# A change to a kernel

A Trainium2 kernel in Tile for eight cores. Each change is traced through the code before it is run; then its result is given, and at the end why.

## The reference

~~~python
import jax, jax.numpy as jnp
from jax import lax
import numpy as np
D_MODEL = 1024
BATCH = 1
SEQ = 512
DEPTH = 2
N_HEADS = 8
N_KV_HEADS = 2
HEAD_DIM = 64
GQA_GROUP = N_HEADS // N_KV_HEADS
ATTN_WIDTH = N_HEADS * HEAD_DIM
KV_WIDTH = N_KV_HEADS * HEAD_DIM
WINDOW = 128
BLOCK = 128
ROPE_THETA = 500000.0
ROT_DIM = HEAD_DIM // 4
POOL_SIZES = (2, 4, 8, 16)
POOL_WIDTH = D_MODEL // 2
POOL_GROUP = POOL_WIDTH // len(POOL_SIZES)
N_BRANCHES = 2
IN_WIDTH = ATTN_WIDTH + 2 * KV_WIDTH + POOL_WIDTH + N_BRANCHES * D_MODEL
D_FF = 2816
EPS = 1e-6
kernel_name = "hybrid_swa_pool_macaron_encoder"
def rms_norm(x, g):
    x32 = x.astype(jnp.float32)
    y = x32 * lax.rsqrt(jnp.mean(x32 * x32, axis=-1, keepdims=True) + EPS)
    return (y * g.astype(jnp.float32)).astype(x.dtype)
def swiglu(u, w1, w3, w2):
    return (jax.nn.silu(u @ w1) * (u @ w3)) @ w2
def rope_tables(s):
    inv_freq = 1.0 / (ROPE_THETA ** (jnp.arange(0, ROT_DIM, 2, dtype=jnp.float32) / ROT_DIM))
    ang = jnp.arange(s, dtype=jnp.float32)[:, None] * inv_freq[None, :]
    return jnp.cos(ang), jnp.sin(ang)
def partial_rope(t, cos, sin):
    half = ROT_DIM // 2
    t32 = t.astype(jnp.float32)
    t1 = t32[..., :half]
    t2 = t32[..., half:ROT_DIM]
    c = cos[None, :, None, :]
    s = sin[None, :, None, :]
    rot = jnp.concatenate([t1 * c - t2 * s, t2 * c + t1 * s, t32[..., ROT_DIM:]], axis=-1)
    return rot.astype(t.dtype)
def banded_blocks(t):
    b, s = t.shape[0], t.shape[1]
    nb = s // BLOCK
    tp = jnp.pad(t, ((0, 0), (BLOCK, BLOCK), (0, 0), (0, 0)))
    parts = [tp[:, i * BLOCK:i * BLOCK + s].reshape(b, nb, BLOCK, t.shape[2], t.shape[3]) for i in range(3)]
    return jnp.concatenate(parts, axis=2)
def windowed_gqa(q, k, v, sink):
    b, s = q.shape[0], q.shape[1]
    nb = s // BLOCK
    qb = q.reshape(b, nb, BLOCK, N_KV_HEADS, GQA_GROUP, HEAD_DIM)
    kb = banded_blocks(k)
    vb = banded_blocks(v)
    scores = jnp.einsum('bnqhgd,bnkhd->bhgnqk', qb, kb).astype(jnp.float32) * (HEAD_DIM ** -0.5)
    blk = jnp.arange(nb)[:, None, None]
    qpos = blk * BLOCK + jnp.arange(BLOCK)[None, :, None]
    kpos = blk * BLOCK - BLOCK + jnp.arange(3 * BLOCK)[None, None, :]
    valid = (jnp.abs(qpos - kpos) <= WINDOW) & (kpos >= 0) & (kpos < s)
    scores = jnp.where(valid, scores, -1e30)
    sink_logit = jnp.broadcast_to(
        sink.astype(jnp.float32).reshape(1, N_KV_HEADS, GQA_GROUP, 1, 1, 1), scores.shape[:-1] + (1,))
    probs = jax.nn.softmax(jnp.concatenate([scores, sink_logit], axis=-1), axis=-1)[..., :-1]
    out = jnp.einsum('bhgnqk,bnkhd->bnqhgd', probs.astype(v.dtype), vb)
    return out.reshape(b, s, ATTN_WIDTH)
def multiscale_pool(p, pool_w, pool_scale):
    b, s, _ = p.shape
    p32 = p.astype(jnp.float32)
    cs = jnp.concatenate([jnp.zeros((b, 1, POOL_WIDTH), jnp.float32), jnp.cumsum(p32, axis=1)], axis=1)
    t = jnp.arange(s)
    outs = []
    for gi, w in enumerate(POOL_SIZES):
        sl = slice(gi * POOL_GROUP, (gi + 1) * POOL_GROUP)
        lo = jnp.clip(t - w // 2, 0, s)
        hi = jnp.clip(t + w // 2, 0, s)
        cnt = (hi - lo).astype(jnp.float32)[None, :, None]
        csg = cs[..., sl]
        mean = (jnp.take(csg, hi, axis=1) - jnp.take(csg, lo, axis=1)) / cnt
        outs.append(mean - p32[..., sl])
    pooled = jnp.stack(outs, axis=2).astype(p.dtype)
    mixed = jnp.einsum('bsgc,gcd->bsgd', pooled, pool_w).reshape(b, s, POOL_WIDTH)
    return mixed * pool_scale
def token_mixer(u, w_in, b_gate, attn_sink, pool_w, pool_scale, w_br_attn, w_br_pool, w_out, cos, sin):
    b, s, _ = u.shape
    proj = u @ w_in
    splits = np.cumsum([ATTN_WIDTH, KV_WIDTH, KV_WIDTH, POOL_WIDTH, D_MODEL]).tolist()
    q, k, v, p, ga, gb = jnp.split(proj, splits, axis=-1)
    q = partial_rope(q.reshape(b, s, N_HEADS, HEAD_DIM), cos, sin)
    k = partial_rope(k.reshape(b, s, N_KV_HEADS, HEAD_DIM), cos, sin)
    v = v.reshape(b, s, N_KV_HEADS, HEAD_DIM)
    y_attn = windowed_gqa(q, k, v, attn_sink) @ w_br_attn
    y_pool = multiscale_pool(p, pool_w, pool_scale) @ w_br_pool
    gate_a = jax.nn.sigmoid(ga + b_gate[:D_MODEL])
    gate_b = jax.nn.sigmoid(gb + b_gate[D_MODEL:])
    return (gate_a * y_attn + gate_b * y_pool) @ w_out
def _w(key, shape, fan_in):
    return jax.random.normal(key, shape, jnp.float32) * (fan_in ** -0.5)
def _gain(key, shape):
    return 1.0 + 0.05 * jax.random.normal(key, shape, jnp.float32)
def setup_float32(seed: int = 0) -> dict:
    key = jax.random.key(0)
    ks = jax.random.split(key, 22)
    L = DEPTH
    return {
        "x": jax.random.normal(ks[0], (BATCH, SEQ, D_MODEL), jnp.float32),
        "ffn1_norm": _gain(ks[1], (L, D_MODEL)),
        "ffn1_w1": _w(ks[2], (L, D_MODEL, D_FF), D_MODEL),
        "ffn1_w3": _w(ks[3], (L, D_MODEL, D_FF), D_MODEL),
        "ffn1_w2": _w(ks[4], (L, D_FF, D_MODEL), D_FF),
        "mix_norm": _gain(ks[5], (L, D_MODEL)),
        "w_in": _w(ks[6], (L, D_MODEL, IN_WIDTH), D_MODEL),
        "b_gate": 0.02 * jax.random.normal(ks[7], (L, N_BRANCHES * D_MODEL), jnp.float32),
        "attn_sink": 0.5 * jax.random.normal(ks[8], (L, N_HEADS), jnp.float32),
        "pool_w": _w(ks[9], (L, len(POOL_SIZES), POOL_GROUP, POOL_GROUP), POOL_GROUP),
        "pool_scale": _gain(ks[10], (L, POOL_WIDTH)),
        "w_branch_attn": _w(ks[11], (L, ATTN_WIDTH, D_MODEL), ATTN_WIDTH),
        "w_branch_pool": _w(ks[12], (L, POOL_WIDTH, D_MODEL), POOL_WIDTH),
        "w_out": _w(ks[13], (L, D_MODEL, D_MODEL), D_MODEL),
        "ffn2_norm": _gain(ks[14], (L, D_MODEL)),
        "ffn2_w1": _w(ks[15], (L, D_MODEL, D_FF), D_MODEL),
        "ffn2_w3": _w(ks[16], (L, D_MODEL, D_FF), D_MODEL),
        "ffn2_w2": _w(ks[17], (L, D_FF, D_MODEL), D_FF),
        "final_norm": _gain(ks[18], (D_MODEL,)),
    }
def reference_float32(x, ffn1_norm, ffn1_w1, ffn1_w3, ffn1_w2, mix_norm, w_in, b_gate, attn_sink, pool_w,
              pool_scale, w_branch_attn, w_branch_pool, w_out, ffn2_norm, ffn2_w1, ffn2_w3, ffn2_w2,
              final_norm):
    cos, sin = rope_tables(x.shape[1])
    h = x
    for l in range(DEPTH):
        h = h + 0.5 * swiglu(rms_norm(h, ffn1_norm[l]), ffn1_w1[l], ffn1_w3[l], ffn1_w2[l])
        h = h + token_mixer(rms_norm(h, mix_norm[l]), w_in[l], b_gate[l], attn_sink[l], pool_w[l],
                            pool_scale[l], w_branch_attn[l], w_branch_pool[l], w_out[l], cos, sin)
        h = h + 0.5 * swiglu(rms_norm(h, ffn2_norm[l]), ffn2_w1[l], ffn2_w3[l], ffn2_w2[l])
    return rms_norm(h, final_norm)
_drawn_inputs = setup_float32
def setup_float32(seed=0):
    import zlib
    import numpy as np
    out = dict(_drawn_inputs(seed))
    spreads = {}
    factors = {'b_gate': 8.0, 'attn_sink': 25.66}
    for name, (base, spread) in spreads.items():
        noise = np.random.default_rng([zlib.crc32(name.encode()), seed]).standard_normal(out[name].shape)
        drawn = base * np.exp(spread * noise) if base else spread * noise
        out[name] = __import__('jax').numpy.asarray(drawn.astype(out[name].dtype))
    for name, factor in factors.items():
        out[name] = (out[name] * factor).astype(out[name].dtype)
    return out
def setup_inputs():
    return {k: jnp.asarray(v).astype(jnp.bfloat16) for k, v in setup_float32(0).items()}
def reference(**inputs):
    out = reference_float32(**{k: v.astype(jnp.float32) for k, v in inputs.items()})
    return jax.tree.map(lambda v: v.astype(jnp.bfloat16), out)
~~~

## The kernel

This version passes the check below. Parts that the changes do not touch are left out, as marked.

~~~python
import math
import ml_dtypes
import numpy as np
import concourse.bass as bass
import concourse.tile as tile
from concourse import mybir
BF = mybir.dt.bfloat16
F32 = mybir.dt.float32
ACT = mybir.ActivationFunctionType
ALU = mybir.AluOpType
AX = mybir.AxisListType
GROUPS = [list(range(8))]
ALL = ("core_a", "core_b", "hbm")
D = 1024
S = 512
T = 128
NQ = 4
HID = 352
KC = 8
EPS = 1e-6
# ... lines 21 to 43 left out
    sc = 64 ** -0.5
# ... lines 45 to 70 left out
class Bank:
    def __init__(self):
        self.idx = None
        self.tile = None
# ... lines 75 to 78 left out
        self.eng, self.cost, self.fn, self.key, self.lat = eng, cost, fn, key, lat
        self.deps = [d for d in deps if d is not None]
        self.alloc, self.free, self.tab, self.release, self.kind, self.dma = alloc, free, tab, release, kind, dma
# ... lines 82 to 87 left out
    def add(self, eng, cost, fn, deps=(), key=0.0, lat=None, alloc=(), free=(), tab=None, release=0.0, kind=None,
            dma=0.0, name=""):
        t = Task(eng, cost, fn, deps, key, LAT[eng] if lat is None else lat, alloc, free, tab, release, kind, dma, name)
        self.tasks.append(t)
        return t
# ... lines 93 to 202 left out
        order.sort(key=lambda t: t.start)
        return order
def kernel(tc, ins, outs):
# ... lines 206 to 213 left out
    sc = Sched()
    PE, DVE, AC, POOL, SP = "PE", "DVE", "ACT", "POOL", "SP"
    MM = 0.066
    def v(n, f=1.0):
        return 0.068 + n / 960.0 / f
    def a(n):
        return 0.052 + n / 1200.0
# ... lines 221 to 225 left out
    ):
        def bank(b, dt=F32):
            b.tile = pp.tile([128, 512 if dt == F32 else 1024], dt, tag=f"bank{b.idx}", name=f"bank{b.idx}")
            return b.tile
        W, WT, ld = {}, {}, {}
        regs = {}
        def pid():
            if "pid" not in regs:
                regs["pid"] = nc.sync.partition_id()
            return regs["pid"]
        nload = [0]
        def load(name, fn, cost, tile_=None, gated=False, eng="SP"):
            k = nload[0]
            nload[0] += 1
            deps = []
            if gated:
                deps = [sc.add(DVE, 0.03, lambda: nc.vector.memset(tile_, 0.0), key=-500, release=20.0 + nload[0], name="hold")]
            ld[name] = sc.add(eng, 0.57 if eng == SP else 0.1, fn, deps=deps, key=k if eng == SP else k - 5000, kind="load", dma=cost, name="ld " + str(name))
        def dma(dst, src, eng=None):
            return lambda: (eng or nc.sync).dma_start(out=dst(), in_=src())
        own = lambda: bass.ds(pid() * 128, 128)
        x_sb = [io.tile([128, D], BF, tag=f"part{t}", name=f"x{t}") for t in range(4)]
        cst_sb = cp.tile([128, 512], BF, name="cst_sb")
        vec = cp.tile([32, 128], BF, name="vec")
        xo_sb = cp.tile([128, 4, 128], BF, name="xo_sb")
# ... lines 251 to 256 stand in the diff
        for n, l in FF:
            for h in range(2):
                w13 = wp.tile([128, 4, 2, HID], BF, name=f"{n}w13_{l}{h}")
                W[n, "w13", l, h] = w13
                W[n, "w1", l, h], W[n, "w3", l, h] = w13[:, :, 0, :], w13[:, :, 1, :]
            for h in range(3):
                W[n, "w2", l, h] = wp.tile([128, D], BF, name=f"{n}w2_{l}{h}")
        for l in range(2):
            W["win", l] = wp.tile([128, KC, 512], BF, name=f"win_{l}")
            W["wba", l] = wp.tile([128, 4, 128], BF, name=f"wba_{l}")
            W["wpc", l] = wp.tile([128, 4, 128], BF, name=f"wpc_{l}")
            W["wbp", l] = wp.tile([128, 4, 128], BF, name=f"wbp_{l}")
            W["pw", l] = wp.tile([128, 4, 128], BF, name=f"pw_{l}")
            W["wo", l] = wp.tile([128, KC, 128], BF, name=f"wo_{l}")
        def load_x(t):
            load(("x", t), dma(lambda: x_sb[t][:], lambda: ins["x"][0, t * 128:(t + 1) * 128, :]), 0.73)
        def load_up(n, l, gated=True, mid=None):
            if not gated:
                for i, (w, h) in enumerate([("w1", 0), ("w1", 2), ("w3", 0), ("w3", 2)]):
                    if i == 2 and mid:
                        mid()
                    src = ins[f"{n}_{w}"][l].rearrange("(r p) f -> p r f", p=128)
# ... lines 279 to 282 left out
            for h in range(4):
                for w in ("w1", "w3"):
                    src = ins[f"{n}_{w}"][l].rearrange("(r p) f -> p r f", p=128)
                    tt = W[n, w, l, h // 2][:, 2 * (h % 2):2 * (h % 2) + 2, :]
                    load((n, w, l, h), dma(lambda tt=tt: tt, lambda src=src, h=h: src[:, 2 * h:2 * h + 2, :]), 0.53, tt[0:1, 0, 0:1], gated)
        def load_down(n, l, gated=True):
            src = ins[f"{n}_w2"][l]
# ... lines 290 to 294 left out
        def load_win(l, which, gated=True):
            src = ins["w_in"][l].rearrange("(r p) f -> p r f", p=128)
# ... lines 297 to 306 left out
        def load_br(l, gated=True):
# ... lines 308 to 310 left out
                     ("wo", dma(lambda: W["wo", l][:], lambda: ins["w_out"][l].rearrange("(p j) f -> p j f", j=8)), W["wo", l][0:1, 0, 0:1], .73)]
            for n, fn, tt, c in items:
                load((n, l), fn, c, tt, gated)
        load(("vec", 0), dma(lambda: vec[0:8, :], lambda: ins["ffn1_norm"][0, :].rearrange("(r p) -> r p", p=128), nc.scalar), 0.02, eng=AC)
        load("id", dma(lambda: cst_sb[:, 0:128], lambda: cst_d[:, 0:128]), 0.19)
        load_x(0)
        load_up("ffn1", 0, False, mid=lambda: load_x(1))
        load_x(2)
        load_down("ffn1", 0, False)
        load_x(3)
        load("cst", dma(lambda: cst_sb[:, 128:512], lambda: cst_d[:, 128:512]), 0.37)
        load("xo", dma(lambda: xo_sb[:], lambda: ins["x"][0].rearrange("(t p) d -> p t d", p=128)[:, :, own()]), 0.73)
        load(("vec", 1), dma(lambda: vec[8:9, :], lambda: ins["ffn1_norm"][1:2, own()]), 0.02)
        load(("vec", 2), dma(lambda: vec[9:11, :], lambda: ins["mix_norm"][:, own()]), 0.02)
        load(("vec", 3), dma(lambda: vec[11:13, :], lambda: ins["ffn2_norm"][:, own()]), 0.02)
        load(("vec", 4), dma(lambda: vec[13:14, :], lambda: ins["final_norm"][own()].unsqueeze(0)), 0.02)
        load(("vec", 5), dma(lambda: vec[14:18, :], lambda: ins["b_gate"].rearrange("l (a x) -> (l a) x", a=2)[:, own()]), 0.02)
        load(("vec", 6), dma(lambda: vec[18:26, :], lambda: ins["pool_scale"].rearrange("l (g d) -> (l g) d", d=128)), 0.02)
# ... lines 329 to 334 stand in the diff
        load_up("ffn2", 0)
        load_down("ffn2", 0)
        load_up("ffn1", 1)
        load_down("ffn1", 1)
        load_win(1, ["q", "k", "v", "p", "ga", "gb"])
        load_br(1)
        load_up("ffn2", 1)
        load_down("ffn2", 1)
        ones = cp.tile([128, 128], BF, name="ones")
        vcol = cp.tile([128, 32], F32, name="vcol")
        hbias = cp.tile([128, 4], F32, name="hbias")
        h_own = [cp.tile([128, T], F32, name=f"h_own{q}") for q in range(NQ)]
        u = [cp.tile([128, KC, T + 2], BF, name=f"u{q}") for q in range(NQ)]
        rx = [cp.tile([128, KC, T], BF, name=f"rx{q}") for q in range(NQ)]
        r1 = [cp.tile([128, KC, T], BF, name=f"r1{q}") for q in range(NQ)]
        nc.vector.memset(vec[:], 0.0)
        nc.vector.memset(ones[:], 1.0)
        zeros = cp.tile([128, 128], BF, name="zeros")
# ... lines 353 to 372 left out
        def vt(lo, hi, key, deps):
            b = Bank()
            t1 = sc.add(PE, 0.06, lambda: nc.tensor.transpose(bank(b, BF)[:, 0:32], vec[:], ident[0:32, 0:32]), deps + [ld["id"]], key, alloc=[b], name="vt")
# ... lines 376 to 381 left out
        hres = [None] * NQ
        hb_bank = Bank()
        def x_own():
            tp = bank(hb_bank, BF)
# ... lines 386 to 388 left out
        for q in range(NQ):
            hres[q] = sc.add(DVE, v(128), lambda q=q: nc.vector.tensor_scalar(h_own[q][:], hb_bank.tile[:, q * 128:(q + 1) * 128], 2.0, None, ALU.mult),
                             [txo], 60, free=[hb_bank] if q == NQ - 1 else [], name="hres")
        def rstd(q, key, st, deps, need32, row=True, need2=False):
            def pow_():
                if row:
                    st["rs"] = io.tile([128, 1], BF, tag=f"rs{q}b", name="rs")
                    nc.gpsimd.tensor_tensor(st["rs"][:], st["ss"][:, 1:2], mhalf[:, 0:1], op=ALU.pow)
            def pow32_():
                st["rs32"] = io.tile([128, 1], F32, tag=f"rs{q}f", name="rs32")
                nc.gpsimd.tensor_tensor(st["rs32"][:], st["ss"][:, 1:2], mhalf[:, 0:1], op=ALU.pow)
            def pow2_():
                st["rs2"] = io.tile([128, 2], F32, tag=f"rs{q}t", name="rs2")
                nc.gpsimd.tensor_tensor(st["rs2"][:], st["ss"][:], mhalf[:], op=ALU.pow)
            out_ = {}
            t7 = None
            if row:
                t7 = sc.add(POOL, 0.51, pow_, deps, key, name="pow")
# ... lines 407 to 413 stand in the diff
                def row_():
                    st["row"] = io.tile([128, T], F32, tag=f"row{q}", name="row")
                    nc.scalar.copy(st["row"][:], b2.tile[:, 0:T])
                out_["row"] = sc.add(AC, a(128), row_, [t8], key - 1000, free=[b2], name="row")
            return out_
        ready = [None] * NQ
        for q in range(NQ):
            key = 0 + q * 10
            st = {}
            def sq_(q=q, st=st):
                junk = io.tile([128, D], BF, tag="junk", name="junk")
                st["sx"] = io.tile([128, 1], F32, tag=f"sx{q}", name="sx")
                nc.scalar.activation(junk[:], x_sb[q][:], ACT.Square, accum_out=st["sx"][:])
            t1 = sc.add(AC, 1.04, sq_, [ld["x", q]], key + 5, name="xsq")
            def eps_(q=q, st=st):
                st["ss"] = io.tile([128, 2], F32, tag=f"ss{q}", name="ss")
                nc.vector.tensor_scalar(st["ss"][:, 1:2], st["sx"][:], D * EPS, None, ALU.add)
                nc.vector.tensor_scalar(st["ss"][:, 0:1], st["sx"][:], D * EPS, 4.0, ALU.add, ALU.mult)
            t1 = sc.add(DVE, 0.16, eps_, [t1], key, name="eps")
            rowdeps = rstd(q, key, st, [t1], False, True, True)
            b = Bank()
            def xt_(q=q, b=b):
                tp = bank(b, BF)
                for r in range(KC):
                    nc.tensor.transpose(tp[:, r * T:(r + 1) * T], x_sb[q][:, r * T:(r + 1) * T], ident)
            t4 = sc.add(PE, 8 * MM, xt_, [ld["x", q], ld["id"]], key, alloc=[b], name="xT")
            fs = []
            t5 = sc.add(DVE, v(640), lambda q=q, b=b: nc.vector.tensor_tensor(
                u[q][:, 0:5, 0:T], b.tile[:, 0:640].rearrange("p (r t) -> p r t", r=5), vcol[:, 0:5, None].to_broadcast([128, 5, T]), op=ALU.mult), [t4, vt0], key, name="xg")
            fs.append(t5)
            for r in range(5, 8):
# ... lines 445 to 450 stand in the diff
            st = {}
            def wbs_(l=l):
                nc.vector.tensor_tensor(W["wbp", l][:], W["wbp", l][:], vcol[:, 18 + 4 * l:22 + 4 * l, None].to_broadcast([128, 4, 128]), op=ALU.mult)
            t1 = sc.add(DVE, v(512), wbs_, [ld["wbp", l], vt1], key, name="fold")
            b = Bank()
            def pwt_(l=l, b=b):
                tp = bank(b, BF)
                for j in range(4):
                    nc.tensor.transpose(tp[:, j * 128:(j + 1) * 128], W["pw", l][:, j, :], ident)
            t2 = sc.add(PE, 4 * MM, pwt_, [ld["pw", l], ld["id"]], key, alloc=[b], name="fold")
            def pwc_(l=l, b=b, st=st):
                nc.scalar.copy(W["pw", l][:], b.tile[:, 0:512].rearrange("p (j c) -> p j c", j=4))
            t3 = sc.add(AC, a(512), pwc_, [t2], key, free=[b], name="fold")
            b = Bank()
            def fm_(l=l, b=b):
                bk = bank(b)
                for j in range(4):
                    for g in range(4):
                        nc.tensor.matmul(bk[32 * g:32 * g + 32, j * 128:(j + 1) * 128], W["pw", l][:, j, 32 * g:32 * g + 32], W["wbp", l][:, g, :], start=True, stop=True, tile_position=(0, 32 * g))
# ... lines 470 to 487 stand in the diff
                nc.vector.tensor_scalar(st["msg"][:, 0:T], h_own[q][:], gcol, None, ALU.mult)
            def sq_():
                st["sq"] = io.tile([128, T], BF, tag=f"sq{q}", name="sq")
                nc.scalar.activation(st["sq"][:], h_own[q][:], ACT.Square)
            t1 = sc.add(AC, 0.2, sq_, [th], key - 1000, name="sq")
            t2 = sc.add(DVE, v(128), msg_, [th, gx32], key - 1000, name="msg")
            b = Bank()
            t3 = sc.add(PE, 0.02, lambda: nc.tensor.matmul(bank(b)[:, 0:2], st["sq"][:], one4[:], start=True, stop=True), [t1], key - 2000, alloc=[b], name="stat")
            t4 = sc.add(DVE, 0.08, lambda: nc.vector.tensor_tensor(st["msg"][:, T:T + 2], b.tile[:, 0:2], eps4[:], op=ALU.add), [t3, t2], key - 1000, free=[b], name="stat")
            t5 = exchange(u[q], lambda: st["msg"], [t2, t4], key, repeat="R p f -> S p R f")
            def red_():
# ... lines 499 to 506 stand in the diff
            st = {}
            rst, deps, rd_ = cur
            b0, b1 = Bank(), Bank()
            def up(b, first, w, m, at, nn, rs=range(KC)):
                def f():
                    if first:
                        bank(b)
                    for r in rs:
                        nc.tensor.matmul(b.tile[0:nn, at:at + T], w(r)[:, m * 128:m * 128 + nn], u[q][:, r, 0:T], start=r == 0, stop=r == KC - 1)
                return f
            wl = [ld[n, "w1", l, h] for h in range(4)]
            wl3 = [ld[n, "w3", l, h] for h in range(4)]
            ps, pt = {}, []
            prev = None
            def tail(ks):
                def f():
                    if 0 in ks:
                        bank(b1)
                    for r in range(KC):
                        w = W[n, "w13", l, r // 4][:, r % 4, ks[0]:ks[-1] + 1, 256:HID]
                        nc.tensor.matmul(b1.tile[:, ks[0] * 96:ks[-1] * 96 + 96].rearrange("p (k f) -> p k f", f=96), u[q][:, r, 0:T], w, start=r == 0, stop=r == KC - 1)
# ... lines 528 to 531 left out
            for un in units:
                if un[0] == "t":
                    ks = {"t": (0, 1), "t0": (0,), "t1": (1,)}[un]
                    prev = sc.add(PE, 8 * MM * 0.75 * len(ks), tail(ks), [*deps, *(wl if 0 in ks else []), *(wl3 if 1 in ks else []), prev], key, alloc=[b1] if 0 in ks else [], name="tail")
                    pt = prev
                else:
                    m, k = un
                    prev = sc.add(PE, 8 * MM, up(b0, un == (0, 0), (w1, w3)[k], m, (2 * k + m) * T, 128), [*deps, *(wl if k == 0 else wl3), prev], key, alloc=[b0] if un == (0, 0) else [], name="up")
                    ps[m, k] = prev
            def ab0():
                st["ab"] = io.tile([128, 4, T], BF, tag=f"ab{q}", name="ab")
                nc.vector.tensor_tensor(st["ab"][:, 0:4, :], b0.tile[:].rearrange("p (m t) -> p m t", m=4), rst["row"][:, None, :].to_broadcast([128, 4, T]), op=ALU.mult)
            def th0():
                st["th"] = io.tile([128, 2, T], F32, tag=f"th{q}", name="th")
                nc.scalar.activation(st["th"][:], st["ab"][:, 0:2, :], ACT.Tanh, scale=0.5)
            def tht():
                st["tht"] = io.tile([128, 96], F32, tag=f"tht{q}", name="tht")
                nc.scalar.activation(st["tht"][:], b1.tile[:, 0:96], ACT.Tanh, scale=rst["rs2"][:, 0:1])
            def abt():
                st["abt"] = io.tile([128, 96], F32, tag=f"abt{q}", name="abt")
                nc.vector.scalar_tensor_tensor(st["abt"][:], st["tht"][:], 1.0, b1.tile[:, 0:96], op0=ALU.add, op1=ALU.mult)
# ... lines 553 to 561 stand in the diff
                if "act" not in st:
# ... lines 563 to 571 stand in the diff
                pr = None
                for cpair in range(2):
                    def dn(b=b, hh=hh, cpair=cpair):
                        if cpair == 0:
                            bank(b)
                        for c in (4 * hh + 2 * cpair, 4 * hh + 2 * cpair + 1):
                            for m in range(3):
# ... lines 579 to 595 stand in the diff
                nc.vector.tensor_tensor(st["s4"][:], rx[q][:, 0:4, :], rx[q][:, 4:8, :], op=ALU.add)
            def s2_():
                st["s2"] = io.tile([128, 2, T], BF, tag=f"s2{q}", name="s2")
                nc.vector.tensor_tensor(st["s2"][:], st["s4"][:, 0:2, :], st["s4"][:, 2:4, :], op=ALU.add)
# ... lines 600 to 620 stand in the diff
            gts = []
            for q in range(NQ):
                k = key + q * 10
                st = {}
                rst, dq, rd_ = cur[q]
                b = Bank()
                def qk_(q=q, b=b):
                    bk = bank(b)
                    for r in range(KC):
                        nc.tensor.matmul(bk[:, 0:T], win[:, r, 0:128], u[q][:, r, 0:T], start=r == 0, stop=r == KC - 1)
                p1 = sc.add(PE, 8 * MM, qk_, [*dq, ld["win", l, "q", 0], ld["win", l, "k", 0]], k, alloc=[b], name="qk")
                bv = Bank()
                def vp_(q=q, bv=bv):
                    bk = bank(bv)
                    for r in range(KC):
                        nc.tensor.matmul(bk[:, 0:128], u[q][:, r, 0:T], win[:, r, 384:512], start=r == 0, stop=r == KC - 1)
                p2 = sc.add(PE, 8 * MM, vp_, [p1, ld["win", l, "v", 0], ld["win", l, "p", 0]], k, alloc=[bv], name="vp")
                def xcs_(q=q, st=st, b=b):
                    st["xcs"] = io.tile([128, 2, T], BF, tag=f"xcs{q}", name="xcs")
                    nc.vector.tensor_tensor(st["xcs"][:], b.tile[:, None, 0:T].to_broadcast([128, 2, T]), rope_sb[:, :, q * T:(q + 1) * T], op=ALU.mult)
                d1 = sc.add(DVE, v(256), xcs_, [p1, ld["rope"]], k, name="xcs")
# ... lines 642 to 653 left out
                    nc.scalar.activation(vz[:, q, :].rearrange("p (c x) -> p c x", x=8)[:, :, 0:4], b.tile[:, 0:64].rearrange("p (c x) -> p c x", x=4), ACT.Copy, scale=rst["rs32"][:])
                def ppc_(q=q, b=bv, rst=rst):
                    nc.scalar.activation(pz[:, q, :].rearrange("p (c x) -> p c x", x=8)[:, :, 4:8], b.tile[:, 64:128].rearrange("p (c x) -> p c x", x=4), ACT.Copy, scale=rst["rs32"][:])
# ... lines 657 to 681 left out
            for i in range(NQ):
# ... lines 683 to 685 left out
                NKC = nk * 128
# ... lines 687 to 702 left out
                    st["pr"] = io.tile([128, 385], BF, tag=f"pr{i}", name="pr")
                    st["den"] = io.tile([128, 1], F32, tag=f"den{i}", name="den")
                    nc.scalar.activation(st["pr"][:, 0:NKC + 1], b.tile[:, 0:NKC + 1], ACT.Exp, bias=st["nm"][:], accum_out=st["den"][:])
# ... lines 706 to 716 left out
                        nc.tensor.matmul(b.tile[:, kk * 128:(kk + 1) * 128], st["pr"][:, kk * 128:(kk + 1) * 128], st["dg"][:], start=True, stop=True)
                p2 = sc.add(PE, nk * MM, pt_, [d3], k - 1000, name="PT")
                def ptc_(i=i, b=b, st=st, nk=nk):
                    st["pt"] = io.tile([128, 3, 128], BF, tag=f"pt{i}", name="pt")
                    nc.scalar.copy(st["pt"][:, 0:nk, :], b.tile[:, 0:nk * 128].rearrange("p (k q) -> p k q", k=nk))
# ... lines 722 to 725 left out
                        nc.tensor.matmul(ob, vz[:, j0 + kk, :], st["pt"][:, kk, :], start=kk == 0, stop=False)
# ... lines 727 to 738 left out
            for q in range(NQ):
# ... lines 740 to 742 left out
                def br_(q=q, b=b):
                    bk = bank(b)
# ... lines 745 to 747 left out
                p1 = sc.add(PE, 8 * MM, br_, [t_r1[q], tg[q], ld["wba", l], *fold[l]], k, alloc=[b], name="branch")
                def t1_(q=q, b=b, st=st):
                    st["t1"] = io.tile([128, 2, T], F32, tag=f"t1{q}", name="t1")
                    nc.vector.scalar_tensor_tensor(st["t1"][:], gts[q]["g"][:], 1.0, b.tile[:, 0:2 * T].rearrange("p (h t) -> p h t", h=2), op0=ALU.add, op1=ALU.mult)
                def z_(q=q, st=st):
                    st["z"] = io.tile([128, T], BF, tag=f"z{q}", name="z")
                    nc.vector.tensor_tensor(st["z"][:], st["t1"][:, 0, :], st["t1"][:, 1, :], op=ALU.add)
                d2 = sc.add(DVE, v(256), t1_, [p1, tg[q]], k, free=[b], name="t1")
                d3 = sc.add(DVE, v(128), z_, [d2], k, name="z")
                x2 = exchange(rx[q], lambda st=st: st["z"], [d3], k, repeat="R (p j) f -> S (R p) j f", sizes={"p": 16, "j": 8})
                b = Bank()
                def wo_(q=q, b=b):
                    bk = bank(b)
                    for r in range(KC):
                        nc.tensor.matmul(bk[:, 0:T], wo[:, r, :], rx[q][:, r, :], start=r == 0, stop=r == KC - 1)
                p2 = sc.add(PE, 8 * MM, wo_, [x2, ld["wo", l]], k + 10, alloc=[b], name="wo")
                th = sc.add(DVE, v(128), lambda q=q, b=b: nc.vector.tensor_tensor(h_own[q][:], h_own[q][:], b.tile[:, 0:T], op=ALU.add), [p2, hres[q]], k + 10, free=[b], name="h")
                hres[q] = th
                res.append(gather_h(q, k + 10, th, gcol, False, need2=True))
            return res
        col = lambda k: vcol[:, k:k + 1]
        cur = ready
        for l in range(2):
# ... lines 771 to 798 stand in the diff
                if t.eng == PE:
                    if t.start - at > 0.3:
                        spin(int((t.start - at - 0.2) / MM))
                    at = t.start + t.cost
                t.fn()
    kernel.sched = sc
~~~

## The check

Each version is built for the chip and then run in the instruction-level simulator with its race detector on. The run must end, and the outputs must be finite and agree with the reference within bounds. A version can fail by a data race, a semaphore race, a deadlock, NaN or inf, wrong values, a read of memory that it has not written, or a refusal by the build. The simulator fills memory that was never written with NaN and refuses most reads of bytes that still belong to an earlier tile. Tile gives a tile its slot at its first write; tiles of one tag take their slots in the order in which the code first writes them, while other ready work may be reordered; a deadlock over slots is found when the kernel is built.

## Change 1, to the kernel above

~~~diff
--- before.py
+++ after.py
@@ -251,6 +251,7 @@
         rope_sb = cp.tile([128, 2, S], F32, name="rope_sb")
         pool_sb = cp.tile([128, 400], BF, name="pool_sb")
         sinkr = cp.tile([1, 2], BF, name="sinkr")
+        gfin = cp.tile([1, 128], BF, name="gfin")
         ident, swapm = cst_sb[:, 0:128], cst_sb[:, 128:256]
         mask_lo, mask_hi = cst_sb[:, 256:384], cst_sb[:, 384:512]
         FF = [("ffn1", 0), ("ffn2", 0), ("ffn1", 1), ("ffn2", 1)]
@@ -329,6 +330,7 @@
         load_win(0, "qkvp", False)
         load("rope", dma(lambda: rope_sb[:], lambda: rope_d[:, :].rearrange("p (a s) -> p a s", a=2)), 1.46)
         load("pool", dma(lambda: pool_sb[:], lambda: pool_d[bass.ds((pid() // 2) * 128, 128), :]), 0.3)
+        load("gfin", dma(lambda: gfin[:], lambda: ins["final_norm"][own()].unsqueeze(0)), 0.02)
         load("sink", dma(lambda: sinkr[:], lambda: ins["attn_sink"].rearrange("l h -> h l")[bass.ds(pid(), 1), :]), 0.02)
         load_win(0, ["ga", "gb"])
         load_br(0)
@@ -407,7 +409,7 @@
             if need32:
                 out_["rs32"] = sc.add(POOL, 0.51, pow32_, [*deps, t7], key, name="pow32")
             if need2:
-                out_["rs2"] = sc.add(POOL, 0.51, pow2_, [*deps, t7], key, name="pow2")
+                out_["rs2"] = sc.add(POOL, 0.66, pow2_, [*deps, t7], key, name="pow2")
             if row:
                 b2 = Bank()
                 t8 = sc.add(PE, MM, lambda: nc.tensor.matmul(bank(b2)[:, 0:T], st["rs"][:].to_broadcast([128, 128]), ident, start=True, stop=True), [t7, ld["id"]], key - 2000, alloc=[b2], name="row")
@@ -445,6 +447,16 @@
                 fs.append(sc.add(AC, 0.25, lambda q=q, b=b, r=r: nc.scalar.activation(
                     u[q][:, r, 0:T], b.tile[:, r * T:(r + 1) * T], ACT.Copy, scale=vcol[:, r:r + 1]), [t4, vt0, t5 if r == 7 else None], key, free=[b] if r == 7 else [], name="xg"))
             ready[q] = (st, fs, rowdeps)
+        grow = cp.tile([128, 128], F32, name="grow")
+        ident32 = cp.tile([128, 128], F32, name="ident32")
+        hT = [cp.tile([128, T + 1], F32, name=f"hT{q}") for q in range(NQ)]
+        rxh = [cp.tile([128, KC, 64], BF, name=f"rxh{i}") for i in range(2)]
+        for q in range(NQ):
+            nc.gpsimd.memset(hT[q][:, T:T + 1], math.sqrt(4.0 * D * EPS / 8))
+        gbk = Bank()
+        t_g = sc.add(PE, MM, lambda: nc.tensor.matmul(bank(gbk)[:, 0:128], ones[0:1, :], gfin[0:1, :], start=True, stop=True), [ld["gfin"]], 590, alloc=[gbk], name="grow")
+        t_g = sc.add(AC, a(128), lambda: nc.scalar.activation(grow[:], gbk.tile[:, 0:128], ACT.Copy, scale=32.0), [t_g], 590, free=[gbk], name="grow")
+        t_i32 = sc.add(DVE, v(128), lambda: nc.vector.tensor_copy(ident32[:], ident), [ld["id"]], 590, name="ident32")
         fold = {}
         for l in range(2):
             key = 230 + 300 * l + 5
@@ -470,18 +482,18 @@
             t4 = sc.add(PE, 7 * MM, fm_, [t1, t3], key, alloc=[b], name="fold")
             fold[l] = [sc.add(AC, a(512), lambda l=l, b=b: nc.scalar.copy(
                 W["wpc", l][:], b.tile[:].rearrange("p (j c) -> p j c", j=4)), [t4], key, free=[b], name="fold")]
-        NX = 4 * 2 * NQ + 2 * 3 * NQ
+        NX = 4 * 2 * NQ + 2 * 3 * NQ + 1
         xno = [0]
         ccs = {}
-        def exchange(dst, get_src, deps, key, view=None, **kw):
+        def exchange(dst, get_src, deps, key, view=None, dma=0.735, **kw):
             k = xno[0]
             xno[0] += 1
             def go():
                 cc = ccs["cc"]
                 inc = cc.remote_dma_broadcast_einops(view(dst) if view else dst[:], get_src()[:], remote_sem=cc.sems[k], **kw)
                 cc.wait_inc(cc.sems[k], inc, acquire=[dst[:]])
-            return sc.add(POOL, 0.1, go, deps, key, kind="x", dma=0.735, name="xchg")
-        def gather_h(q, key, th, gcol, need32, final=False, need2=False):
+            return sc.add(POOL, 0.1, go, deps, key, kind="x", dma=dma, name="xchg")
+        def gather_h(q, key, th, gcol, need32, need2=False):
             st = {}
             def msg_():
                 st["msg"] = io.tile([128, T + 2], BF, tag=f"msg{q}", name="msg")
@@ -499,8 +511,7 @@
                 st["ss"] = io.tile([128, 2], F32, tag=f"ss{q}", name="ss")
                 nc.vector.tensor_reduce(st["ss"][:], u[q][:, :, T:T + 2].rearrange("p r c -> p c r"), axis=AX.X, op=ALU.add)
             t6 = sc.add(DVE, 0.09, red_, [t5], key - 1000, name="ssum")
-            st["t_sq"] = t1
-            return st, [t5], rstd(q, key - 1000, st, [t6], need32 or final, not final, need2)
+            return st, [t5], rstd(q, key - 1000, st, [t6], need32, True, need2)
         def ffn(n, l, q, key, cur, gcol, need32, final=False, by_w=False):
             w1 = lambda r: W[n, "w1", l, r // 4][:, r % 4, :]
             w3 = lambda r: W[n, "w3", l, r // 4][:, r % 4, :]
@@ -553,9 +564,9 @@
             def actt():
                 st["actt"] = io.tile([128, 96], BF, tag=f"actt{q}", name="actt")
                 nc.vector.scalar_tensor_tensor(st["actt"][:], st["abt"][:], rst["rs2"][:, 1:2], b1.tile[:, 96:192], op0=ALU.mult, op1=ALU.mult)
-            y0 = sc.add(AC, a(96), tht, [pt, rd_["rs2"]], key, name="tht")
+            y0 = sc.add(AC, 0.224, tht, [pt, rd_["rs2"]], key, name="tht")
             y1 = sc.add(DVE, v(96), abt, [y0], key, name="abt")
-            y2 = sc.add(DVE, v(96), actt, [y1], key, name="actt")
+            y2 = sc.add(DVE, 0.23, actt, [y1], key, name="actt")
             y3 = sc.add(PE, MM, lambda: nc.tensor.matmul(b1.tile[0:96, 256:256 + T], st["actt"][:], ident, start=True, stop=True), [y2, ld["id"]], key - 2, name="tailT")
             m1 = sc.add(AC, a(128), lambda: nc.scalar.copy(act_tile()[0:96, 2, :], b1.tile[0:96, 256:256 + T]), [y3], key, free=[b1], name="tailc")
             def act_tile():
@@ -563,9 +574,11 @@
                     st["act"] = io.tile([128, 3, T], BF, tag=f"act{q}", name="act")
                 return st["act"]
             x0 = sc.add(DVE, v(512), ab0, [ps[1, 1], rd_["row"]], key, free=[b0], name="ab")
-            s0 = sc.add(AC, a(256), th0, [x0], key, name="tanh")
+            s0 = sc.add(AC, 0.3, th0, [x0], key, name="tanh")
             g0 = sc.add(DVE, v(256), lambda: nc.vector.scalar_tensor_tensor(act_tile()[:, 0:2, :], st["th"][:, 0:2, :], 1.0, st["ab"][:, 0:2, :], op0=ALU.add, op1=ALU.mult), [s0], key, name="silu")
             m0 = sc.add(DVE, v(256, 1.9), lambda: nc.vector.tensor_tensor(st["act"][:, 0:2, :], st["act"][:, 0:2, :], st["ab"][:, 2:4, :], op=ALU.mult), [g0], key, name="act")
+            if final:
+                return finish(l, q, key, st, n, m0, m1)
             ev = []
             for hh in range(2):
                 b = Bank()
@@ -579,17 +592,11 @@
                                 nn = 128 if m < 2 else 96
                                 nc.tensor.matmul(b.tile[:, (c % 4) * T:(c % 4 + 1) * T], W[n, "w2", l, m][0:nn, c * 128:(c + 1) * 128], st["act"][0:nn, m, :], start=m == 0, stop=m == 2)
                     pr = sc.add(PE, 6 * MM, dn, [m0, m1, pr, *(ld[n, "w2", l, h] for h in range(3))], key - 1, alloc=[b] if cpair == 0 else [], name="down")
-                def evac(b=b, hh=hh, eng=None, lo=0, hi=4):
+                def evac(b=b, hh=hh):
                     if "part" not in st:
                         st["part"] = io.tile([128, KC, T], BF, tag=f"part{q}", name="part")
-                    (eng or nc.scalar.copy)(st["part"][:, 4 * hh + lo:4 * hh + hi, :], b.tile[:, lo * T:hi * T].rearrange("p (a t) -> p a t", t=T))
-                if final and q == NQ - 1 and hh == 1:
-                    e1 = sc.add(AC, a(256), lambda f=evac: f(lo=0, hi=2), [pr], key, name="evac")
-                    e2 = sc.add(DVE, v(256), lambda f=evac: f(lo=2, hi=4, eng=nc.vector.tensor_copy), [pr], key, name="evac")
-                    e3 = sc.add(POOL, 0.0, lambda: None, [e1, e2], key, lat=0.0, free=[b], name="join")
-                    ev += [e1, e2]
-                else:
-                    ev.append(sc.add(AC, a(512), evac, [pr], key, free=[b], name="evac"))
+                    nc.scalar.copy(st["part"][:, 4 * hh:4 * hh + 4, :], b.tile[:].rearrange("p (a t) -> p a t", t=T))
+                ev.append(sc.add(AC, a(512), evac, [pr], key, free=[b], name="evac"))
             tx = exchange(rx[q], lambda: st["part"], ev, key, rearrange="R p S f -> S p R f")
             def s4_():
                 st["s4"] = io.tile([128, 4, T], BF, tag=f"s4{q}", name="s4")
@@ -600,21 +607,96 @@
             def s1_():
                 st["s1"] = io.tile([128, T], F32, tag=f"s1{q}", name="s1")
                 nc.vector.tensor_tensor(st["s1"][:], st["s2"][:, 0, :], st["s2"][:, 1, :], op=ALU.add)
-            if final and q == NQ - 1:
+            t = sc.add(DVE, v(512, 1.9), s4_, [tx], key, name="s4")
+            t = sc.add(DVE, v(256, 1.9), s2_, [t], key, name="s2")
+            t = sc.add(DVE, v(128), s1_, [t], key, name="s1")
+            t = sc.add(DVE, v(128), lambda: nc.vector.scalar_tensor_tensor(h_own[q][:], st["s1"][:], 0.5, h_own[q][:], op0=ALU.mult, op1=ALU.add), [t, hres[q]], key, name="h")
+            hres[q] = t
+            return gather_h(q, key, t, gcol, need32, not need32)
+        fin = {}
+        def finish(l, q, key, st, n, m0, m1):
+            last = q == NQ - 1
+            b = Bank()
+            t = sc.add(PE, 4 * MM, lambda b=b: nc.tensor.transpose(bank(b)[:, 0:T], h_own[q][:], ident32[:]), [hres[q], t_i32], key + 1, alloc=[b], name="hT")
+            t_h = sc.add(AC, a(128), lambda b=b: nc.scalar.copy(hT[q][:, 0:T], b.tile[:, 0:T]), [t], key + 1, free=[b], name="hT")
+            ev, tx = [], []
+            for hh in range(2):
+                b = Bank()
+                def dn(b=b, hh=hh):
+                    bk = bank(b)
+                    for m in range(3):
+                        nn = 128 if m < 2 else 96
+                        nc.tensor.matmul(bk[:].rearrange("p (r f) -> p r f", r=8), st["act"][0:nn, m, :], W[n, "w2", l, m][0:nn, :].rearrange("p (r f) -> p r f", r=8)[:, :, 64 * hh:64 * hh + 64], start=m == 0, stop=m == 2)
+                pr = sc.add(PE, 12 * MM, dn, [m0, m1, *(ld[n, "w2", l, h] for h in range(3))], key - 1 + 0.1 * hh, alloc=[b], name="down")
+                def evac(b=b, hh=hh, f=None, lo=0, hi=8):
+                    if last:
+                        if ("part", hh) not in st:
+                            st["part", hh] = io.tile([128, KC, 64], BF, tag=f"part{q}{hh}", name="part")
+                        dst = st["part", hh][:, lo:hi, :]
+                    else:
+                        if "part" not in st:
+                            st["part"] = io.tile([128, KC, T], BF, tag=f"part{q}", name="part")
+                        dst = st["part"][:, lo:hi, 64 * hh:64 * hh + 64]
+                    f(dst, b.tile[:, 64 * lo:64 * hi].rearrange("p (r f) -> p r f", f=64))
+                if last:
+                    e1 = sc.add(AC, a(256), lambda f=evac: f(f=nc.scalar.copy, hi=4), [pr], key, name="evac")
+                    e2 = sc.add(DVE, v(256), lambda f=evac: f(f=nc.vector.tensor_copy, lo=4), [pr], key, name="evac")
+                    sc.add(POOL, 0.0, lambda: None, [e1, e2], key, lat=0.0, free=[b], name="join")
+                    tx.append(exchange(rxh[hh], lambda hh=hh: st["part", hh], [e1, e2], key + 0.1 * hh, rearrange="R p S f -> S p R f", dma=0.37))
+                else:
+                    ev.append(sc.add(AC, a(512), lambda f=evac: f(f=nc.scalar.copy), [pr], key, free=[b], name="evac"))
+            if last:
                 bs = Bank()
-                def sum_():
-                    bk = bank(bs)
-                    for r in range(KC):
-                        nc.tensor.matmul(bk[:, 0:T], ident, rx[q][:, r, :], start=r == 0, stop=r == KC - 1)
-                t = sc.add(PE, 8 * MM, sum_, [tx], key - 2000, alloc=[bs], name="sum")
-                t = sc.add(DVE, v(128), lambda: nc.vector.scalar_tensor_tensor(h_own[q][:], bs.tile[:, 0:T], 0.5, h_own[q][:], op0=ALU.mult, op1=ALU.add), [t, hres[q]], key, free=[bs], name="h")
+                t = None
+                for hh in range(2):
+                    def sum_(hh=hh):
+                        if hh == 0:
+                            bank(bs)
+                        for r in range(KC):
+                            nc.tensor.matmul(bs.tile[:, 64 * hh:64 * hh + 64], ident, rxh[hh][:, r, :], start=r == 0, stop=r == KC - 1)
+                    t = sc.add(PE, 4 * MM, sum_, [tx[hh], t], key - 2000, alloc=[bs] if hh == 0 else [], name="sum")
+                src = lambda: bs.tile[:, 0:T]
             else:
+                tx = exchange(rx[q], lambda: st["part"], ev, key, rearrange="R p S f -> S p R f")
+                def s4_():
+                    st["s4"] = io.tile([128, 4, T], BF, tag=f"s4{q}", name="s4")
+                    nc.vector.tensor_tensor(st["s4"][:], rx[q][:, 0:4, :], rx[q][:, 4:8, :], op=ALU.add)
+                def s2_():
+                    st["s2"] = io.tile([128, 2, T], BF, tag=f"s2{q}", name="s2")
+                    nc.vector.tensor_tensor(st["s2"][:], st["s4"][:, 0:2, :], st["s4"][:, 2:4, :], op=ALU.add)
+                def s1_():
+                    st["s1"] = io.tile([128, T], F32, tag=f"s1{q}", name="s1")
+                    nc.vector.tensor_tensor(st["s1"][:], st["s2"][:, 0, :], st["s2"][:, 1, :], op=ALU.add)
                 t = sc.add(DVE, v(512, 1.9), s4_, [tx], key, name="s4")
                 t = sc.add(DVE, v(256, 1.9), s2_, [t], key, name="s2")
                 t = sc.add(DVE, v(128), s1_, [t], key, name="s1")
-                t = sc.add(DVE, v(128), lambda: nc.vector.scalar_tensor_tensor(h_own[q][:], st["s1"][:], 0.5, h_own[q][:], op0=ALU.mult, op1=ALU.add), [t, hres[q]], key, name="h")
-            hres[q] = t
-            return gather_h(q, key, t, gcol, need32, final, not need32 and not final)
+                src = lambda: st["s1"][:]
+            t = sc.add(DVE, v(128), lambda: nc.vector.scalar_tensor_tensor(hT[q][:, 0:T], src(), 0.5, hT[q][:, 0:T], op0=ALU.mult, op1=ALU.add), [t, t_h], key - 1000, free=[bs] if last else [], name="h")
+            def sq_():
+                if "msg" not in st:
+                    st["msg"] = io.tile([128, T + 2], BF, tag=f"msg{q}", name="msg")
+                st["sq"] = io.tile([128, T + 1], BF, tag=f"sq{q}f", name="sq")
+                nc.scalar.activation(st["sq"][:], hT[q][:], ACT.Square, accum_out=st["msg"][:, T:T + 2].bitcast(F32))
+            def msg_():
+                if "msg" not in st:
+                    st["msg"] = io.tile([128, T + 2], BF, tag=f"msg{q}", name="msg")
+                nc.vector.tensor_tensor(st["msg"][:, 0:T], hT[q][:, 0:T], grow[:], op=ALU.mult)
+            t1 = sc.add(AC, 0.35, sq_, [t], key - 1000, name="sq")
+            t2 = sc.add(DVE, v(128), msg_, [t, t_g], key - 1000, name="msg")
+            t5 = exchange(u[q], lambda: st["msg"], [t1, t2], key, repeat="R p f -> S p R f")
+            def red_():
+                st["ss"] = io.tile([128, 2], F32, tag=f"ss{q}", name="ss")
+                nc.vector.tensor_reduce(st["ss"][:, 1:2], u[q][:, :, T:T + 2].bitcast(F32).rearrange("p r o -> p (r o)"), axis=AX.X, op=ALU.add)
+            t6 = sc.add(DVE, 0.09, red_, [t5], key - 1000, name="ssum")
+            r = rstd(q, key - 1000, st, [t6], True, False)
+            def o_():
+                st["o"] = io.tile([128, KC, T], BF, tag=f"part{q}", name="o")
+                nc.vector.tensor_scalar(st["o"][:], u[q][:, :, 0:T], st["rs32"][:], None, ALU.mult)
+            if last:
+                fin[NQ - 2].deps.append(t5)
+            d = sc.add(DVE, v(1024, 3.7), o_, [r["rs32"]], key, name="o")
+            fin[q] = sc.add(SP, 0.57, lambda: nc.sync.dma_start(out=out[0, q * T:(q + 1) * T, :], in_=st["o"][:].rearrange("p r t -> p (r t)")), [d], key, kind="load", dma=0.73, name="out")
+            return None
         def mixer(l, key, cur, gcol):
             win, wba, wpc, wo = W["win", l], W["wba", l], W["wpc", l], W["wo", l]
             tq, tv, tg = [], [], []
@@ -771,28 +853,8 @@
             cur = [ffn("ffn1", l, q, 100 + 300 * l + q * 10, cur[q], col(9 + l), True, by_w=l == 0) for q in range(NQ)]
             cur = mixer(l, 200 + 300 * l, cur, col(11 + l))
             cur = [ffn("ffn2", l, q, 300 + 300 * l + q * 10, cur[q], col(8) if l == 0 else col(13), False, l == 1) for q in range(NQ)]
-        for q in range(NQ):
-            st, deps, rd_ = cur[q]
-            b = Bank()
-            def tr_(q=q, b=b):
-                tp = bank(b, BF)
-                for r in range(KC):
-                    nc.tensor.transpose(tp[:, r * T:(r + 1) * T], u[q][:, r, 0:T], ident)
-            p1 = sc.add(PE, 8 * MM, tr_, deps, 1000 + q, alloc=[b], name="outT")
-            def o_(q=q, b=b, st=st, hh=0, eng="a"):
-                if "o" not in st:
-                    st["o"] = io.tile([128, D], BF, tag=f"part{q}", name="o")
-                sl = slice(hh * 512, hh * 512 + 512)
-                if eng == "a":
-                    nc.scalar.activation(st["o"][:, sl], b.tile[:, sl], ACT.Copy, scale=st["rs32"][:])
-                else:
-                    nc.vector.tensor_scalar(st["o"][:, sl], b.tile[:, sl], st["rs32"][:], None, ALU.mult)
-            last = q == NQ - 1
-            d1 = sc.add(AC, 0.57, lambda f=o_: f(hh=0), [p1, rd_["rs32"], cur[3][0]["t_sq"] if q == 2 else None], 1000 + q, name="o")
-            d2 = sc.add(DVE if last else AC, 0.4 if last else 0.57, lambda f=o_, last=last: f(hh=1, eng="v" if last else "a"), [p1, rd_["rs32"], None if last else d1], 1000 + q, name="o")
-            fr = sc.add(SP, 0.57, lambda q=q, st=st: nc.sync.dma_start(out=out[0, q * T:(q + 1) * T, :], in_=st["o"][:]), [d1, d2], 1000 + q, free=[b], kind="load", dma=0.73, name="out")
         order = sc.plan()
-        with tc.manual_schedule(), tc.collective(replica_groups=GROUPS, shared_outs=[t[:] for t in (*u, *rx, *r1)], sems=NX) as cc:
+        with tc.manual_schedule(), tc.collective(replica_groups=GROUPS, shared_outs=[t[:] for t in (*u, *rx, *rxh, *r1)], sems=NX) as cc:
             ccs["cc"] = cc
             at, lead = 1.2, 0.0
             for t in order:
~~~

### Trace

1. Hunks in order.
 - `gfin`: new [1,128] bf16 tile and an ungated load from `final_norm[own()]`.
 - Cost numbers for `pow2`, `tht`, `actt` and `tanh` change, which affects planning only.
 - New tiles: `grow`, `ident32`, four `hT` [128,129] F32, two `rxh` [128,8,64]. There is a Pool memset of column 128 of each `hT`, and tasks build `grow` and `ident32`.
 - `NX` gains 1, and `exchange` gains `dma=`.
 - `gather_h` loses `final` and `t_sq`.
 - `ffn` returns `finish(...)` when `final`; the special final evac and sum paths leave it.
 - `finish` is new: token-major down projection, exchange, norm and store. Its tags include `part{q}`, `part30`, `part31`, `sq{q}f`, `msg{q}`, `ss{q}`.
 - The final transpose loop goes, and `shared_outs` gains `rxh`.

2. Semaphore count. `exchange` takes `cc.sems[k]` with `k = xno[0]`. Four FFN passes over 4 `q` with two exchanges each give 32, and two mixers with 3×4 give 24, so 56. In `finish`, q=0..2 call it for `rx` and `u`, while q=3 calls it for `rxh[0]`, `rxh[1]` and `u`. The total is 57, so the last k is 56 and `NX` = 32+24+1 = 57 covers it. Each k is used once, so no wait can be met by another exchange.

3. Layout of the down projection. `lhsT = st["act"][0:nn, m, :]` is [nn,128 tokens]. The moving operand is `W2[0:nn]` viewed [nn,8,64] at columns r*128+64*hh. Output is 8*64 = 512 fp32, exactly one bank, and the K rows are 128, 128 and 96 on both operands. For hh=0, r=7 the columns are 896..959; for hh=1 they are 960..1023. Part[token, r, f] thus belongs to core r, and `R p S f -> S p R f` sends block S to core S. The arriving [token, R, f] is summed over R, yielding the receiver's own features. The shapes hold for both `rx` (f=128) and `rxh` (f=64).

4. Does the second sum destroy the first? Both halves use `bs`; hh=1 begins with `start=r == 0`. The Trainium skill's PSUM page says such a matmul clears bits over the bank, not data. The hh=0 group has finished because the hh=1 task lists `t` among its deps and TensorE matmuls complete in order, so columns 0..63 keep their sums. The reader comes after both and frees `bs`.

5. `hT`. Transpose input `h_own[q]` is F32, `ident32` is F32, and the bank is F32: one element size throughout, output 512 bytes. `t_i32` and `hres[q]` are deps, and `t_h` copies to `hT[:,0:T]`. At this call `hres[q]` is the mixer's `h` task, and the final pass no longer updates `h_own`. Column 128 is written by the Pool memset, emitted earlier in program order, so the Square over 129 columns reads only written bytes. Tile adds the wait.

6. Scale. `hres` starts as 2.0*x, so `hT` = 2h, which the 0.5*down addition doubled by the `ab` arithmetic keeps as before. The extra column squared is 4*D*EPS/8 per core, and 8 cores make 4*D*EPS. The `pow` at `mhalf` is taken to be -1/2; its definition is left out. `grow` = 32*g and 32 = sqrt(1024), so the result is 2h*32*g/(2*sqrt(sum+D*EPS)), the reference's value. `grow` is a broadcast of g over 128 partitions through K=1 matmul `ones[0:1,:]` by `gfin[0:1,:]`, after `ld["gfin"]`.

7. Packed statistic. `accum_out=st["msg"][:, T:T+2].bitcast(F32)` covers bytes 256..259, 4-byte aligned, one fp32. `msg_` writes bytes 0..255, so the two writers are disjoint, and whichever is emitted first creates the tile. The send depends on both. In `u[q]` the row is 130 bf16 = 260 bytes, so the view has step 65 fp32 and start byte 256+260r: r=0 256, r=4 1296, r=7 2076, all multiples of 4. `"p r o -> p (r o)"` joins a size-1 dim; the merged dim is 8 at step 65. Whether the builder accepts that merge is not printed. `ss[:,1:2]` is written and `pow32_` reads only that column; `row` and `need2` are false, so unwritten column 0 is never read.

8. Could the packed bits count as NaN? The low half of an fp32 sum, seen as bf16, has all exponent bits set about once in 256. With 4*128*8 = 4096 sums several are likely. No compute instruction reads those columns as bf16: `o_` takes `0:T`, `red_` takes fp32, and the exchange is a same-dtype copy with no cast. A finiteness test on copied bytes would matter, but nothing printed shows one; this remains a residual risk.

9. Remote overwrite of `u[q]`. Peers broadcast into it only after receiving this core's part, whose `dn` needs `m0` and `m1`, and those follow every `up` and `tail` matmul reading `u[q]`. Remote writes to `rx[q]` follow the same chain: last readers were the mixer's `wo` matmuls, before the gather that started the peers' pass. `rxh` has no earlier reader and is in `shared_outs`.

10. Slots. For q<3, `part` and then `o` share `part{q}`: `o` follows the exchange, the norm and `rs32`, so the first tile's reader is already issued. For q=3 the partials use `part30` and `part31`, and `o` takes `part3` from an older tile whose send came before. No cycle appears.

11. Shared PSUM evac. For q=3, ScalarE reads columns 0..255 and VectorE 256..511 of one bank, a collision if simultaneous. Tile serialises any same-bank pair of two engines within a tensor, which orders them. The `join` task frees the bank after both. `hh` and `b` are bound as defaults, so each lambda keeps its own bank.

12. Late dependency. `fin[NQ - 2].deps.append(t5)` edits the q=2 store after creation. `t5` does not depend on that store, so the graph stays acyclic. The planner's body is left out. Removed waits, `t_sq` and `d1`/`d2`, were on tasks that no longer exist; the new store depends on `d`, and Tile tracks `o`.

13. Operands. `o_` reads bf16 [128,8,128] with an F32 [128,1] scalar. The `h` op has at most one PSUM input. Pool only touches SBUF. Growth is near 8 KiB with the pool depths unseen, so no total can be formed.

14. Weighing. No printed line fails. The riskiest new access is the fp32 statistic carried in bf16 columns; the aligned `bitcast(F32)` at both ends closes its addressing, and the exchange dependency on both `sq` and `msg` closes its ordering. The forecast is a pass, with doubt over the size-1 merge, the late dependency and any finiteness test on copies.

Verdict before the run: it passes the check (chance of passing: 73 in 100).

### Result

The version produced NaN or inf.

~~~text
concourse.bass_interp.WorkerFailure: Worker process crashed during simulation: 2 (exit code 1), 3 (exit code 1), 6 (exit code 1)
Worker 2 raised bass_rust.NonfiniteError: msg_3195 has 1 nan elements, 0.006009615384615385%
(The other workers' errors are in this exception's `raised`, and on stderr.)
~~~

## Trying a fix

Step 8 named this fault as a residual risk. `msg_3195` is worker 2's tile: 1 element at 0.0060096% means 16640 elements, 128*130 in bf16. One half of a packed fp32 sum reads as NaN. The statistic must travel as finite bf16 values.

~~~diff
--- before.py
+++ after.py
@@ -677,5 +677,6 @@
                     st["msg"] = io.tile([128, T + 2], BF, tag=f"msg{q}", name="msg")
                 st["sq"] = io.tile([128, T + 1], BF, tag=f"sq{q}f", name="sq")
-                nc.scalar.activation(st["sq"][:], hT[q][:], ACT.Square, accum_out=st["msg"][:, T:T + 2].bitcast(F32))
+                st["sx"] = io.tile([128, 1], F32, tag=f"sx{q}", name="sx")
+                nc.scalar.activation(st["sq"][:], hT[q][:], ACT.Square, accum_out=st["sx"][:])
             def msg_():
                 if "msg" not in st:
@@ -684,8 +685,13 @@
             t1 = sc.add(AC, 0.35, sq_, [t], key - 1000, name="sq")
             t2 = sc.add(DVE, v(128), msg_, [t, t_g], key - 1000, name="msg")
-            t5 = exchange(u[q], lambda: st["msg"], [t1, t2], key, repeat="R p f -> S p R f")
+            def stat_():
+                nc.vector.tensor_copy(st["msg"][:, T:T + 1], st["sx"][:])
+                nc.vector.scalar_tensor_tensor(st["msg"][:, T + 1:T + 2], st["msg"][:, T:T + 1], -1.0, st["sx"][:], op0=ALU.mult, op1=ALU.add)
+            t3 = sc.add(DVE, 0.16, stat_, [t1, t2], key - 1000, name="stat")
+            t5 = exchange(u[q], lambda: st["msg"], [t2, t3], key, repeat="R p f -> S p R f")
             def red_():
                 st["ss"] = io.tile([128, 2], F32, tag=f"ss{q}", name="ss")
-                nc.vector.tensor_reduce(st["ss"][:, 1:2], u[q][:, :, T:T + 2].bitcast(F32).rearrange("p r o -> p (r o)"), axis=AX.X, op=ALU.add)
+                nc.vector.tensor_reduce(st["ss"][:], u[q][:, :, T:T + 2].rearrange("p r c -> p c r"), axis=AX.X, op=ALU.add)
+                nc.vector.tensor_tensor(st["ss"][:, 1:2], st["ss"][:, 0:1], st["ss"][:, 1:2], op=ALU.add)
             t6 = sc.add(DVE, 0.09, red_, [t5], key - 1000, name="ssum")
             r = rstd(q, key - 1000, st, [t6], True, False)
~~~

Column `T` carries the sum rounded to bf16 and column `T + 1` the remainder, both finite; the receiver adds all sixteen values. The message keeps its size, and `sx{q}` is an existing tag whose tiles are long dead, so space stays equal. The new risks are the extra VectorE task and the reused slot, both small. A second fault after the last exchange, which the NaN hid, weighs more. Chance of passing: 87 in 100.

The patched version passed the check.

The run confirms that carrying the statistic as two finite bf16 columns ends the failure, and that no later fault was hidden; the patched version was not run on a chip. The patch cures the fault and keeps the change. It gives up a full fp32 statistic for a value plus remainder of about 16 bits, and adds three VectorE instructions before `pow32`. "must travel as finite bf16 values" is too strong: an exchange typed fp32 at both ends was not tried. That earlier `sx{q}` tiles are "long dead" rests partly on left-out lines.

## Why change 1 failed

The rule is that, where the checker looks for them, non-finite elements are refused under the dtype in which a tile is read, whatever dtype wrote its bytes. It shows in the message, whose percentage is taken over bf16 elements, and in the check, which lists "NaN or inf". Before the change `tensor_tensor(st["msg"][:, T:T + 2], ...)` converted each sum to bf16, so both columns held finite numbers.

On a chip a same-dtype exchange moves bytes, and `red_` reads them back as fp32, so only the checker objects.

The trace in hindsight. Step 8 derived the mechanism, then left it as a residual risk with "A finiteness test on copied bytes would matter, but nothing printed shows one". The check's text lists "NaN or inf" as a failure without limiting it to compute instructions, and the exchange takes all 130 columns of `st["msg"]` as bf16.

Its "several are likely" was never worked out: 4096 / 256 is 16 over eight cores, about two per core, so failure was close to certain for any test of the copied tile. Step 14 then ranked this among doubts and forecast a pass. Its "No printed line fails" is false: the printed exchange of `st["msg"]` reads the packed halves as bf16. The aligned views and the dependencies settle addressing and order, but not which values those halves spell.

Step 7's open question, the size-1 merge in `rearrange("p r o -> p (r o)")`, is answered by the first run: the build accepted it, since simulation began. The patched version drops that view. The late dependency of step 12, another doubt in step 14, stands unchanged in the patched version, which passed. The 57 semaphores of step 2 hold, and so does 2076 in step 7 as the last start byte.

To carry over. When a change carries fp32 bits inside a bf16 tile, count how often a half reads as bf16 NaN and check whether anything, an exchange included, reads those columns under the bf16 dtype while the checker looks for NaN.
